# A change to a kernel

A Trainium2 kernel in Tile for eight cores. Each change is traced through the code before it is run; then its result is given, and at the end why.

## The inputs

From the reference program:

~~~python
D_MODEL = 1024
BATCH = 1
SEQ = 1024
DEPTH = 1
N_HEADS = 8
HEAD_DIM = 64
ATTN_WIDTH = N_HEADS * HEAD_DIM
IDX_HEADS = 8
IDX_DIM = 64
INDEX_TOPK_MAX = 256
CONV_WIDTH = 512
CONV_GROUPS = 8
CONV_K = 3
N_BRANCHES = 2
D_FF = 2816
FFN_CONV_K = 3
Q_BLOCK = 64
EPS = 1e-6
kernel_name = "hybrid_gated_dsa_shortconv_convffn"
SPLIT_SIZES = (
    ATTN_WIDTH,
    ATTN_WIDTH,
    ATTN_WIDTH,
    IDX_HEADS * IDX_DIM,
    IDX_DIM,
    IDX_HEADS,
    CONV_WIDTH,
    CONV_WIDTH,
    CONV_WIDTH,
    N_BRANCHES * D_MODEL,
)
IN_COLS = sum(SPLIT_SIZES)
_drawn_inputs = setup_float32
def setup_float32(seed: int = 0) -> dict:
    key = jax.random.key(0)
    ks = jax.random.split(key, 16)
    f32 = jnp.float32
    def nrm(k, shape, scale):
        return jax.random.normal(k, shape, f32) * scale
    return {
        "x": jax.random.normal(ks[0], (BATCH, SEQ, D_MODEL), f32),
        "norm_mix_g": 1.0 + nrm(ks[1], (DEPTH, D_MODEL), 0.02),
        "w_in": nrm(ks[2], (DEPTH, D_MODEL, IN_COLS), D_MODEL ** -0.5),
        "b_gate": nrm(ks[3], (DEPTH, N_BRANCHES * D_MODEL), 0.02),
        "w_attn_out": nrm(ks[4], (DEPTH, ATTN_WIDTH, D_MODEL), ATTN_WIDTH ** -0.5),
        "conv_w": nrm(ks[5], (DEPTH, CONV_K, CONV_WIDTH), CONV_K ** -0.5),
        "w_conv_out": nrm(ks[6], (DEPTH, CONV_WIDTH, D_MODEL), CONV_WIDTH ** -0.5),
        "w_o": nrm(ks[7], (DEPTH, D_MODEL, D_MODEL), D_MODEL ** -0.5),
        "norm_ffn_g": 1.0 + nrm(ks[8], (DEPTH, D_MODEL), 0.02),
        "w_up": nrm(ks[9], (DEPTH, D_MODEL, 2 * D_FF), D_MODEL ** -0.5),
        "ffn_conv_w": nrm(ks[10], (DEPTH, FFN_CONV_K, 2 * D_FF), FFN_CONV_K ** -0.5),
        "w_down": nrm(ks[11], (DEPTH, D_FF, D_MODEL), D_FF ** -0.5),
        "norm_final_g": 1.0 + nrm(ks[12], (D_MODEL,), 0.02),
    }
def setup_float32(seed=0):
    import zlib
    import numpy as np
    out = dict(_drawn_inputs(seed))
    spreads = {}
    factors = {'b_gate': 8.0, 'norm_ffn_g': 4.434, 'norm_final_g': 2.894}
    for name, (base, spread) in spreads.items():
        noise = np.random.default_rng([zlib.crc32(name.encode()), seed]).standard_normal(out[name].shape)
        drawn = base * np.exp(spread * noise) if base else spread * noise
        out[name] = __import__('jax').numpy.asarray(drawn.astype(out[name].dtype))
    for name, factor in factors.items():
        out[name] = (out[name] * factor).astype(out[name].dtype)
    return out
def setup_inputs():
    return {k: jnp.asarray(v).astype(jnp.bfloat16) for k, v in setup_float32(0).items()}
~~~

## The kernel

This version passes the check below. Parts that the changes do not touch are left out, as marked.

~~~python
import numpy as np
import ml_dtypes
import concourse.bass as bass
from concourse import mybir
from concourse.libnrt import PhysicalAddress
from concourse.kernels.custom_comms.operand import get_peer_info
BF = mybir.dt.bfloat16
F32 = mybir.dt.float32
ACTF = mybir.ActivationFunctionType
ALU = mybir.AluOpType
AX = mybir.AxisListType
P = 128
NC = 8
D = 1024
KT = 8
FL = 352
FD = [(0, 128), (128, 128), (256, 96)]
FT = [(0, 128, 128), (128, 128, 128), (256, 64, 128)]
EPS = 1e-6
NEG = -1e30
NI = 6
GROUPS = [list(range(8))]
def input_shard_spec():
    eight = ("core_a", "core_b", "hbm")
    return {
        "x": (None, eight, None),
        "w_down": (None, eight, None),
    }
def kernel(tc, ins, outs):
    nc = tc.nc
    bf16 = ml_dtypes.bfloat16
    pid = nc.partition_id()
    dep = mybir.DependencyInfo(mybir.DependencyClass.NoSync, mybir.DependencyReason.SCHED_ONLY)
    sdep = mybir.DependencyInfo(mybir.DependencyClass.Sync, mybir.DependencyReason.DATA)
    ident_d = nc.inline_tensor(np.eye(P, dtype=np.float32).astype(bf16), name="c_ident")
    cst = np.zeros((NC, P, 48), dtype=np.float32)
    pos = np.arange(P)[None, :] + P * np.arange(NC)[:, None]
    cst[:, :, 0] = pos
    cst[:, :, 1] = pos >= 256
    cst[:, :, 2] = np.where(pos >= 256, 0.0, -1e29)
    cst[:, :, 5] = (np.arange(P)[None, :] // 64) == (np.arange(NC)[:, None] % 2)
    cst[:, :, 8:16] = 2.0 * np.arange(1, 9) + 512.0
    cst[:, :, 15] = 1e9
# ... lines 44 to 49 left out
    cst_d = nc.inline_tensor(cst, name="c_tab")
    dmn = np.zeros((NC, P, 2, 64), dtype=np.float32)
    for c_ in range(NC):
        dmn[c_, np.arange(P), c_ % 2, np.arange(P) % 64] = 1.0
    dm_d = nc.inline_tensor(dmn.reshape(NC, P, P).astype(bf16), name="c_dup")
    w_in3 = ins["w_in"][0].rearrange("(k p) c -> p k c", p=P)
    wup3 = ins["w_up"][0].rearrange("(k p) c -> p k c", p=P)
    wo3 = ins["w_o"][0].rearrange("(k p) c -> p k c", p=P)
    x_d = ins["x"][0]
    with tc.sbuf_pool(name="sb", bufs=1) as sb:
        ikx = sb.tile([P, NC, P], BF, name="ikx")
        kv = sb.tile([P, NC, 1024], BF, name="kv")
        xg = sb.tile([P, NC, KT, P], BF, name="xg")
        rs0 = sb.tile([P, NC, 512], BF, name="rs0")
        rs1 = sb.tile([P, NC, 512], BF, name="rs1")
        og = kv[:]
        with tc.collective(replica_groups=GROUPS, shared_outs=[ikx[:], kv[:], xg[:], rs0[:], rs1[:]], sems=21) as cc:
            s_ik, s_xn, s_kv, s_gt, s_ga, s_r0, s_r1, s_r2, s_r3, *s_x = cc.sems
            s_xg, s_out = s_x[0:4], s_x[4:12]
            early_cm = tc.sbuf_pool(name="early", bufs=1)
# ... lines 70 to 72 left out
            def big(name):
                return ps.tile([P, 1024], F32, tag="m2", bufs=3, name=name)
            def one(shape, name, tag="f", dt=F32):
                return ps.tile(shape, dt, tag=tag, bufs=1, name=name)
            x_sb = sb.tile([P, D], BF, name="x_sb")
            nc.sync.dma_start(out=x_sb[:], in_=x_d[:, :])
            junk = sb.tile([P, D], BF, name="junk")
            zz = early.tile([P, 512], BF, name="zz", tag="g1")
            nc.vector.memset(zz[:], 0.0)
            warm = early.tile([P, 1], F32, name="warm")
            nc.vector.memset(warm[:], 1.0)
            nc.scalar.activation(warm[:], warm[:], ACTF.Sqrt)
            p_w = ps.tile([P, 512], F32, tag="m2", bufs=3, name="p_w")
            for i in range(5):
                nc.tensor.matmul(p_w[:], lhsT=zz[:, 0:128], rhs=zz[:], start=True, stop=True)
            gmix = early.tile([1, D], BF, name="gmix", tag="t2d")
            nc.sync.dma_start(out=gmix[:], in_=ins["norm_mix_g"][0:1, :])
            orow = early.tile([1, P], BF, name="orow")
            nc.vector.memset(orow[:], 1.0)
            p_gm = [ps.tile([P, 512], F32, tag="m2", bufs=3, name="p_gm") for c in range(2)]
            for c in range(2):
                mgm = nc.tensor.matmul(p_gm[c][:], lhsT=orow[:], rhs=gmix[:, c * 512:(c + 1) * 512], start=True, stop=True)
            wq = {}
            wki = early.tile([P, KT, 72], BF, name="wki")
            nc.sync.dma_start(out=wki[:], in_=w_in3[:, :, 2048:2120])
            ident = sb.tile([P, P], BF, name="ident")
            nc.sync.dma_start(out=ident[:], in_=ident_d[:, :])
            wA = early.tile([P, KT, 512], BF, name="wA", tag="wA")
            nc.sync.dma_start(out=wA[:, 0:4, :], in_=w_in3[:, 0:4, 1536:2048])
            nc.sync.dma_start(out=wA[:, 4:8, :], in_=w_in3[:, 4:8, 1536:2048])
            tab = sb.tile([P, 48], F32, name="tab")
            nc.sync.dma_start(out=tab[:], in_=cst_d[bass.ds(pid, 1), :, :].rearrange("o p f -> (o p) f"))
            wk = sb.tile([P, KT, 512], BF, name="w_k", tag="w", bufs=7)
            wq["k"] = wk
            nc.sync.dma_start(out=wk[:, 0:5, :], in_=w_in3[:, 0:5, 512:1024])
            vec = early.tile([P, P], BF, name="vec")
            nc.gpsimd.memset(vec[:], 0.0)
            nc.sync.dma_start(out=vec[0:2, :], in_=ins["b_gate"][0].rearrange("(h c) -> h c", h=2)[:, bass.ds(pid * P, P)])
            for half in range(2):
                nc.sync.dma_start(out=vec[2:5, 64 * half:64 * half + 64], in_=ins["conv_w"][0][:, bass.ds(pid * 64, 64)])
            dm = early.tile([P, P], BF, name="dm")
            nc.sync.dma_start(out=dm[:], in_=dm_d[bass.ds(pid, 1), :, :].rearrange("o p f -> (o p) f"))
            vec2 = early.tile([P, P], BF, name="vec2")
            nc.gpsimd.memset(vec2[:], 0.0)
            def wload(nm, src, shape=(P, KT, 512)):
                t = sb.tile(list(shape), BF, name="w_" + nm, tag="w", bufs=7)
                wq[nm] = t
                return nc.sync.dma_start(out=t[:], in_=src)
            kvm = early.tile([P, 1024], BF, name="kvm")
            gsend = early.tile([P, NC, 256], BF, name="gsend")
            gsend2 = early.tile([P, NC, 128], BF, name="gsend2")
            u = early.tile([P, 514], BF, name="u")
            nc.gpsimd.memset(u[0:64, 0:2], 0.0)
            keyrow = early.tile([P, 1024], F32, name="keyrow", tag="t4")
            nc.gpsimd.iota(keyrow[:], pattern=[[1, 1024]], base=0, channel_multiplier=0, allow_small_or_imprecise_dtypes=True)
            n1_add = []
            def rstd_of(src, nm, scale):
                ss = sb.tile([P, 2], F32, name=nm + "_ss")
                nc.scalar.activation(junk[:, 0:512], src[:, 0:512], ACTF.Square, scale=D ** -0.5, accum_out=ss[:, 0:1])
                nc.vector.tensor_tensor_reduce(junk[:, 512:1024], src[:, 512:1024], src[:, 512:1024], 1.0 / D, EPS, ALU.mult, ALU.add, ss[:, 1:2])
                m2 = sb.tile([P, 1], F32, name=nm + "_m2")
                n1_add.append(nc.vector.tensor_tensor(m2[:], ss[:, 0:1], ss[:, 1:2], op=ALU.add))
                rs = sb.tile([P, 1], F32, name=nm + "_rs")
                nc.scalar.activation(rs[:], m2[:], ACTF.Sqrt)
                return rs
            rs = rstd_of(x_sb, "n1", 1.0)
            for i in range(3):
                mm = nc.tensor.matmul(p_w[:], lhsT=zz[:, 0:128], rhs=zz[:], start=True, stop=True)
                tc.add_manual_dep(mm.ins, mgm.ins.name, dep, reason="after gain row")
            xg1 = early.tile([P, D], BF, name="xg1", tag="t2a")
            xn = early.tile([P, D], BF, name="xn", tag="t2b")
            for c in range(2):
                sl = slice(c * 512, (c + 1) * 512)
                mx = nc.vector.tensor_tensor(xg1[:, sl], x_sb[:, sl], p_gm[c][:], op=ALU.mult)
                if c == 0:
                    tc.add_manual_dep(mx.ins, n1_add[0].ins.name, dep, reason="after sum")
                    n1_rec = nc.vector.reciprocal(rs[:], rs[:])
                    tc.add_manual_dep(n1_rec.ins, mx.ins.name, dep, reason="after gain")
                else:
                    tc.add_manual_dep(mx.ins, n1_rec.ins.name, dep, reason="after reciprocal")
# ... lines 153 to 156 left out
            xT = early.tile([P, KT, P], BF, name="xT")
# ... lines 158 to 161 left out
            for i in range(2):
                mw = nc.tensor.matmul(p_w[:], lhsT=zz[:, 0:128], rhs=zz[:], start=True, stop=True)
                tc.add_manual_dep(mw.ins, mm.ins.name, dep, reason="after transposes")
            mxc = nc.scalar.copy(xT[:, 0:4, :], pt0[:])
            wex = early.tile([P, 1], F32, name="wex")
            nc.vector.memset(wex[:], 0.0)
            mwe = nc.scalar.activation(wex[:], wex[:], ACTF.Exp)
            tc.add_manual_dep(mwe.ins, mxc.ins.name, dep, reason="after transposes")
            nc.vector.tensor_copy(xT[:, 4:8, :], pt1[:])
            wik2 = early.tile([P, KT, P], BF, name="wik2", tag="t2c")
            nc.gpsimd.tensor_copy(wik2[:, :, 0:64], wki[:, :, 0:64])
            nc.gpsimd.tensor_copy(wik2[:, :, 64:128], wki[:, :, 0:64])
            ikm = early.tile([P, P], BF, name="ikm")
# ... lines 175 to 181 left out
            gate = early.tile([P, 1], F32, name="gate")
            gm = nc.gpsimd.memset(gate[:], 0.0)
            tc.add_manual_dep(gm.ins, trig.ins.name, dep, reason="after ik send")
            cc.wait_inc(s_ik, 16, acquire=[ikx[:]])
            cc.wait_inc(s_xn, 16, acquire=[xg[:]])
            def gated(d, g, why):
                tc.add_manual_dep(d.ins, g.ins.name, sdep, reason=why)
            gated(nc.sync.dma_start(out=wk[:, 5:8, :], in_=w_in3[:, 5:8, 512:1024]), gm, "behind ik send")
            wc = sb.tile([P, KT, 512], BF, name="w_c", tag="w", bufs=7)
# ... lines 191 to 207 left out
            iqT = early.tile([P, 4, P], BF, name="iqT")
            p_iq = ps.tile([P, 2, 4, P], F32, tag="m2", bufs=3, name="p_iq")
            for b in range(4):
                for k in range(KT):
                    mm = nc.tensor.matmul(p_iq[:, b // 2, b % 2, :], lhsT=wA[:, k, b * P:(b + 1) * P], rhs=xT[:, k, :], start=(k == 0), stop=(k == KT - 1))
                    if b == 0 and k == 0:
                        tc.add_manual_dep(mm.ins, mik.ins.name, dep, reason="after ik")
# ... lines 215 to 219 left out
            iw = early.tile([P, 8], BF, name="iw")
            nc.vector.tensor_scalar(iw[:], p_iw[:], (8 ** -0.5) * (64 ** -0.5), None, op0=ALU.mult)
            dg = early.tile([P, 8, P], BF, name="dg")
            for h0, n in ((0, 2), (2, 3), (5, 3)):
                dgi = nc.gpsimd.tensor_tensor(dg[:, h0:h0 + n, :], ident[:].rearrange("p (o f) -> p o f", o=1).broadcast_to([P, n, P]), iw[:, h0:h0 + n].rearrange("p (h o) -> p h o", o=1).broadcast_to([P, n, P]), op=ALU.mult)
            cbias = early.tile([P, 1024], BF, name="cbias")
            cbi = nc.gpsimd.tensor_scalar(cbias[:], keyrow[:], tab[:, 0:1], NEG, op0=ALU.is_gt, op1=ALU.mult)
            tc.add_manual_dep(cbi.ins, dgi.ins.name, dep, reason="after diag")
# ... lines 228 to 230 left out
            def inorder(mm):
                if prev:
                    tc.add_manual_dep(mm.ins, prev[-1].ins.name, dep, reason="in order")
                prev.append(mm)
                return mm
            def dots(j, cs):
                for h in (2 * j, 2 * j + 1):
                    if h not in rls:
                        rls[h] = early.tile([P, 1024], BF, name="rl", bufs=6)
# ... lines 240 to 248 left out
                for c in cs:
                    nc.scalar.activation(rls[2 * j][:, c * 512:(c + 1) * 512], p_ds[c][0], ACTF.Relu)
                    nc.vector.tensor_scalar(rls[2 * j + 1][:, c * 512:(c + 1) * 512], p_ds[c][1], 0.0, None, op0=ALU.max)
            def accum(j, cs=(0, 1)):
                for c in cs:
                    for h in (2 * j, 2 * j + 1):
                        mm = inorder(nc.tensor.matmul(p_sc[:, c * 512:(c + 1) * 512], lhsT=dg[:, h, :], rhs=rls[h][:, c * 512:(c + 1) * 512],
                                                      start=(h == 0), stop=(h == 7)))
                return mm
            with tc.high_priority():
# ... lines 259 to 269 left out
                S = early.tile([P, 1024], F32, name="S")
                Sp = early.tile([P, 1024], F32, name="Sp")
                jD = early.tile([P, 1024], BF, name="jD", tag="t2d")
                jA = early.tile([P, 1024], BF, name="jA")
                sm = early.tile([P, 64], F32, name="sm")
# ... lines 275 to 278 left out
                wt = early.tile([P, 32], F32, name="wt")
                wti = nc.gpsimd.tensor_scalar(wt[:], tab[:, 16:48], rng, 0.0, op0=ALU.mult, op1=ALU.add)
                T = early.tile([P, 2], F32, name="T", bufs=2)
                nc.vector.tensor_scalar(T[:], tab[:, 3:5], rng, mn, op0=ALU.mult, op1=ALU.add)
                spi = nc.gpsimd.tensor_tensor(Sp[:], S[:], mn.broadcast_to([P, 1024]), op=ALU.subtract)
                tc.add_manual_dep(spi.ins, wti.ins.name, dep, reason="after steps")
                hi = sm[:, 3:4]
                signs = []
                for i in range(NI):
                    cnt = early.tile([P, 4], F32, name="cnt", bufs=2)
# ... lines 289 to 291 left out
                    if i < NI - 1:
                        base = early.tile([P, 2], F32, name="base", bufs=2)
# ... lines 294 to 296 left out
                    if i < NI - 1:
                        T = early.tile([P, 2], F32, name="T", bufs=2)
# ... lines 299 to 302 left out
                M = early.tile([P, 1024], F32, name="M", tag="t4")
# ... lines 304 to 312 left out
                mb = early.tile([P, 1024], BF, name="mb", tag="t2a")
                nc.vector.tensor_scalar(mb[:], Sp[:], thr2, -NEG, op0=ALU.is_lt, op1=ALU.mult)
            p_k = one([P, 4, P], "p_k", "f")
            for b in range(4):
                for k in range(KT):
                    mm = nc.tensor.matmul(p_k[:, b, :], lhsT=wq["k"][:, k, b * P:(b + 1) * P], rhs=xT[:, k, :], start=(k == 0), stop=(k == KT - 1))
                    if b == 0 and k == 0:
                        tc.add_manual_dep(mm.ins, last_acc.ins.name, dep, reason="after scores")
            def behind(ins_, i):
                tc.add_manual_dep(ins_.ins, signs[i].ins.name, dep, reason="between searches")
            behind(nc.scalar.copy(kvm[:, 0:512].rearrange("p (b t) -> p b t", t=P), p_k[:]), 0)
            vecT = sb.tile([P, 64], F32, name="vecT")
# ... lines 325 to 327 left out
            vb = sb.tile([P, 2], F32, name="vb")
            nc.gpsimd.tensor_scalar(vb[:], vecT[:, 0:2], 0.5, 0.0, op0=ALU.mult, op1=ALU.add)
            cch = early.tile([P, 512], BF, name="cch", tag="t2c")
            ccc = early.tile([P, 512], BF, name="ccc")
            ccb = early.tile([P, 512], BF, name="ccb")
            cv = early.tile([P, 512], BF, name="cv", tag="wA")
            gs = early.tile([P, 512], BF, name="gs")
            def packed(nm, off, dst, i):
                t = ps.tile([P, 512], F32, tag="m2", bufs=3, name=nm)
                for k in range(KT):
                    for c in range(2):
                        mm = nc.tensor.matmul(t[64 * c:64 * c + 64, :], lhsT=wc[:, k, off:off + 64], rhs=xg[:, 4 * c:4 * c + 4, k, :], start=(k == 0), stop=(k == KT - 1))
                        if off == 0 and c == 0 and k == 0:
                            tc.add_manual_dep(mm.ins, last_acc.ins.name, dep, reason="after scores")
                behind(nc.scalar.copy(dst[:], t[:]), i)
                return mm
            dw = early.tile([P, 3, P], BF, name="dw")
# ... lines 345 to 348 left out
            for k in range(KT):
                mm = nc.tensor.matmul(p_v[:], lhsT=xT[:, k, :], rhs=wq["v"][:, k, :], start=(k == 0), stop=(k == KT - 1))
                if k == 0:
                    tc.add_manual_dep(mm.ins, last_acc.ins.name, dep, reason="after scores")
            behind(nc.scalar.copy(kvm[:, 512:1024], p_v[:]), 2)
            cc.remote_dma_broadcast_einops(kv[:], kvm[:], remote_sem=s_kv, repeat="R p f -> S p R f")
            gate2 = early.tile([P, 1], F32, name="gate2")
            gm2 = nc.gpsimd.memset(gate2[:], 0.0)
            tc.add_manual_dep(gm2.ins, cc.last_trigger.ins.name, dep, reason="after kv send")
            cc.wait_inc(s_kv, 16, acquire=[kv[:]])
            gated(wload("co", ins["w_conv_out"][0].rearrange("(k p) c -> p k c", p=P), (P, 4, D)), gm2, "behind kv send")
            wload("ao", ins["w_attn_out"][0].rearrange("(k p) c -> p k c", p=P), (P, 4, D))
# ... lines 361 to 364 left out
            qT = early.tile([P, 4, P], BF, name="qT")
            p_q = one([P, 4, P], "p_q", "f")
            for b in range(4):
                for k in range(KT):
                    mm = nc.tensor.matmul(p_q[:, b, :], lhsT=wq["q"][:, k, b * P:(b + 1) * P], rhs=xT[:, k, :], start=(k == 0), stop=(k == KT - 1))
                    if b == 0 and k == 0:
                        tc.add_manual_dep(mm.ins, last_cb.ins.name, dep, reason="after conv")
# ... lines 372 to 378 left out
            def seq(e, ins_):
                if e in last:
                    tc.add_manual_dep(ins_.ins, last[e].ins.name, dep, reason="in order")
                last[e] = ins_
                return ins_
            p_gs = {}
            def gate(i, c, ks, tag="m2"):
                if (i, c) not in p_gs:
                    p_gs[i, c] = ps.tile([P, 512], F32, tag=tag, bufs=3 if tag == "m2" else 1, name="p_g")
                for k in ks:
                    seq("pe", nc.tensor.matmul(p_gs[i, c][:], lhsT=wc[:, k, 256 + 128 * i:384 + 128 * i], rhs=xg[:, 4 * c:4 * c + 4, k, :], start=(k == 0), stop=(k == KT - 1)))
            def gate_out(i, c):
                gdst = gsend[:, 4 * c:4 * c + 4, 0:128] if i else gsend2[:, 4 * c:4 * c + 4, :]
                seq("act", nc.scalar.activation(gdst, p_gs[i, c][:].rearrange("p (r t) -> p r t", t=P), ACTF.Tanh, bias=vb[:, i:i + 1], scale=0.5))
# ... lines 393 to 401 left out
            with tc.high_priority(offset=600):
                aT = early.tile([P, 4, P], BF, name="aT")
                at = early.tile([P, 8, 64], BF, name="at")
                nm = early.tile([P, 8], F32, name="nm")
                sums = early.tile([P, 8], F32, name="sums")
                rec = early.tile([P, 8], F32, name="rec")
                pls, pes, pbs_, pTs, pos = {}, {}, {}, {}, []
                def logits(*hs):
                    for h in hs:
                        pls[h] = big("p_l")
                    for c in range(2):
                        for h in hs:
                            lo_ = 64 * (h % 2)
                            seq("pe", nc.tensor.matmul(pls[h][:, c * 512:(c + 1) * 512], lhsT=qT[lo_:lo_ + 64, h // 2, :],
                                                       rhs=kv[lo_:lo_ + 64, 4 * c:4 * c + 4, (h // 2) * P:(h // 2 + 1) * P], start=True, stop=True))
                def top(h):
                    seq("dve", nc.vector.tensor_tensor_reduce(pls[h][:], mb[:], pls[h][:], 1.0, 3e38, ALU.add, ALU.min, nm[:, h:h + 1]))
                def soft(h):
                    pes[h] = early.tile([P, 1024], BF, name="pe", tag="rl", bufs=6)
                    seq("act", nc.scalar.activation(pes[h][:], pls[h][:], ACTF.Exp, bias=nm[:, h:h + 1], scale=-1.0, accum_out=sums[:, h:h + 1]))
                def flip(h):
                    pbs_[h] = ps.tile([P, KT, P], BF, tag="m2", bufs=3, name="p_bm") if h == 6 else one([P, KT, P], "p_b", "f", BF)
                    for k in range(KT):
                        seq("pe", nc.tensor.transpose(pbs_[h][:, k, :], pes[h][:, k * P:(k + 1) * P], ident[:]))
                def flop(h):
                    pTs[h] = early.tile([P, KT, P], BF, name="pT", bufs=5)
                    seq("dve", nc.vector.tensor_copy(pTs[h][:], pbs_[h][:]))
                def value(h):
                    if not pos:
                        pos.append(one([P, 8, 64], "p_o", "po"))
                    for k in range(KT):
                        seq("pe", nc.tensor.matmul(pos[0][:, h, :], lhsT=pTs[h][:, k, :], rhs=kv[:, k, 512 + 64 * h:576 + 64 * h], start=(k == 0), stop=(k == KT - 1)))
                def norm(hf_):
                    hs = slice(4 * hf_, 4 * hf_ + 4)
                    seq("dve", nc.vector.reciprocal(rec[:, hs], sums[:, hs]))
                    seq("dve", nc.vector.tensor_tensor(at[:, hs, :], pos[0][:, hs, :], rec[:, hs].rearrange("p (h o) -> p h o", o=1).broadcast_to([P, 4, 64]), op=ALU.mult))
                def turn(hf_):
                    p_a = one([P, 2, P], "p_a", "f", BF)
                    for b in range(2):
                        seq("pe", nc.tensor.transpose(p_a[:, b, :], at[:, 4 * hf_ + 2 * b:4 * hf_ + 2 * b + 2, :].rearrange("p a b -> p (a b)"), ident[:]))
                    seq("act", nc.scalar.copy(aT[:, 2 * hf_:2 * hf_ + 2, :], p_a[:]))
                gc = early.tile([P, 8, P], BF, name="gc")
                pco = []
                def convout(b0, b1):
                    if not pco:
                        pco.append(ps.tile([P, 8, P], F32, tag="m2", bufs=3, name="p_co"))
                    for b in range(b0, b1):
                        for k in range(4):
                            seq("pe", nc.tensor.matmul(pco[0][:, b, :], lhsT=wq["co"][:, k, b * P:(b + 1) * P], rhs=cT[:, k, :], start=(k == 0), stop=(k == 3)))
# ... lines 451 to 454 left out
                gate4 = early.tile([P, 1], F32, name="gate4")
                gm4 = nc.gpsimd.memset(gate4[:], 0.0)
                tc.add_manual_dep(gm4.ins, cc.last_trigger.ins.name, dep, reason="after gate send")
                cc.wait_inc(s_gt, 16, acquire=[rs0[:, :, 0:256]])
                for c in range(2):
                    d = wload("o%d" % c, wo3[:, :, c * 512:(c + 1) * 512])
                    if c == 0:
                        gated(d, gm4, "behind gate send")
                cT = early.tile([P, 4, P], BF, name="cT")
# ... lines 464 to 498 left out
                tc.add_manual_dep(cc.last_trigger.ins, cti.ins.name, dep, reason="after conv sum")
                gate3 = early.tile([P, 1], F32, name="gate3")
                gm3 = nc.gpsimd.memset(gate3[:], 0.0)
                tc.add_manual_dep(gm3.ins, cc.last_trigger.ins.name, dep, reason="after gate send")
                cc.wait_inc(s_ga, 16, acquire=[rs1[:, :, 0:128]])
                soft(6)
                flip(4)
# ... lines 506 to 527 left out
                turn(1)
                seq("dve", nc.vector.scalar_tensor_tensor(gc[:], rs0[:, :, 0:128], 1.0, pco[0][:], op0=ALU.add, op1=ALU.mult))
            vecT2 = sb.tile([P, 32], F32, name="vecT2")
            pv2 = one([P, 32], "pv2", "f", BF)
            nc.tensor.transpose(pv2[:], vec2[0:32, :], ident[0:32, 0:32])
            nc.scalar.copy(vecT2[:], pv2[:])
            mg = early.tile([P, 8, P], BF, name="mg")
            pbs = [ps.tile([P, 4, P], F32, tag="m2", bufs=3, name="p_ba") for hh in range(2)]
# ... lines 536 to 540 left out
            for hh in range(2):
                pb = pbs[hh]
                for q in range(2 * hh, 2 * hh + 2):
                    t1 = early.tile([P, 2, P], BF, name="t1", bufs=2)
                    ti = nc.vector.scalar_tensor_tensor(t1[:], rs1[:, 2 * q:2 * q + 2, 0:128], 1.0, pb[:, 2 * (q % 2):2 * (q % 2) + 2, :], op0=ALU.add, op1=ALU.mult)
                    if q:
                        tc.add_manual_dep(ti.ins, mi.ins.name, dep, reason="in order")
                    mi = nc.vector.tensor_tensor(mg[:, 2 * q:2 * q + 2, :], t1[:], gc[:, 2 * q:2 * q + 2, :], op=ALU.add)
            wrs = early.tile([P, 1], F32, name="wrs")
            nc.vector.memset(wrs[:], 1.0)
            seq("act", nc.scalar.activation(wrs[:], wrs[:], ACTF.Sqrt))
            hres = sb.tile([P, D], F32, name="hres")
            chunks = [(0, 512), (512, 256), (768, 128), (896, 128)]
            ss2 = sb.tile([P, 5], F32, name="ss2")
            p_hs = [ps.tile([P, 512], F32, tag="m2", bufs=3, name="p_hh") for c in range(2)]
            last.pop("pe")
            def oproj(c, ks):
                w = (512, 256)[c]
                for k in ks:
                    seq("pe", nc.tensor.matmul(p_hs[c][:, 0:w], lhsT=mg[:, k, :], rhs=wq["o%d" % c][:, k, 0:w], start=(k == 0), stop=(k == KT - 1)))
            oproj(0, (0, 1))
            oproj(1, (0, 1))
# ... lines 563 to 566 left out
            p_h3s = [ps.tile([P, 128], F32, tag="m2", bufs=3, name="p_h3") for c in range(2)]
            for c in range(2):
                for k in range(KT):
                    mlast = seq("pe", nc.tensor.matmul(p_h3s[c][:], lhsT=mg[:, k, :], rhs=wq["o1"][:, k, 256 + 128 * c:384 + 128 * c], start=(k == 0), stop=(k == KT - 1)))
            xn2 = early.tile([P, D], BF, name="xn2", tag="t2b")
            for q, src in enumerate((p_hs[0][:], p_hs[1][:, 0:256], p_h3s[0][:], p_h3s[1][:])):
                c0, w = chunks[q]
                sl = slice(c0, c0 + w)
                nc.vector.scalar_tensor_tensor(hres[:, sl], src, 0.5, x_sb[:, sl], op0=ALU.mult, op1=ALU.add)
                if q == 0:
                    nc.scalar.activation(junk[:, sl], hres[:, sl], ACTF.Square, scale=D ** -0.5, accum_out=ss2[:, 0:1])
                    (nc.gpsimd.tensor_copy if q == 1 else nc.scalar.copy)(xn2[:, sl], hres[:, sl])
                else:
                    (nc.gpsimd.tensor_copy if q == 1 else nc.scalar.copy)(xn2[:, sl], hres[:, sl])
                    if q == 1:
                        nc.vector.tensor_tensor_reduce(junk[:, sl], hres[:, sl], hres[:, sl], 1.0 / D, EPS, ALU.mult, ALU.add, ss2[:, 1:2])
                    if q == 2:
                        nc.vector.tensor_tensor(ss2[:, 3:4], ss2[:, 0:1], ss2[:, 1:2], op=ALU.add)
                    if q == 3:
                        nc.vector.tensor_tensor_reduce(junk[:, 768:1024], hres[:, 768:1024], hres[:, 768:1024], 1.0 / D, ss2[:, 3:4], ALU.mult, ALU.add, ss2[:, 4:5])
            rs2 = sb.tile([P, 1], F32, name="rs2")
            nc.scalar.activation(rs2[:], ss2[:, 4:5], ACTF.Sqrt)
            nc.vector.reciprocal(rs2[:], rs2[:])
            p_w2 = one([P, 512], "p_w2", "po")
            for i in range(6):
                mm = nc.tensor.matmul(p_w2[:], lhsT=ident[:], rhs=cT[:], start=True, stop=True)
                if i == 0:
                    tc.add_manual_dep(mm.ins, mlast.ins.name, dep, reason="after out projection")
            rd = early.tile([P, P], BF, name="rd")
            nc.vector.tensor_scalar(rd[:], ident[:], rs2[:], None, op0=ALU.mult)
            xT2 = early.tile([P, KT, P], BF, name="xT2")
            gv = vecT2[:, 18:26].rearrange("p (k o) -> p k o", o=1)
            pt2s = [one([P, 4, P], "pt2", "po" if kh else "f") for kh in range(2)]
            for k in range(KT):
                mtr = nc.tensor.matmul(pt2s[k // 4][:, k % 4, :], lhsT=xn2[:, k * P:(k + 1) * P], rhs=rd[:], start=True, stop=True)
            qs = [(0, 1), (1, 2), (2, 4), (4, 8)]
            for q, (ka, kb) in enumerate(qs):
                n = kb - ka
                if ka < 4:
                    nc.vector.tensor_tensor(xT2[:, ka:kb, :], pt2s[0][:, ka:kb, :], gv[:, ka:kb, :].broadcast_to([P, n, P]), op=ALU.mult)
                else:
                    for k in range(ka, kb):
                        mxt = nc.scalar.activation(xT2[:, k, :], pt2s[1][:, k - 4, :], ACTF.Copy, scale=vecT2[:, 18 + k:19 + k])
                cc.remote_dma_broadcast_einops(xg[:, :, ka:kb, :].rearrange("p r k t -> p r (k t)"), xT2[:, ka:kb, :].rearrange("p k t -> p (k t)"),
                                               remote_sem=s_xg[q], repeat="R p f -> S p R f")
            for q, (ka, kb) in enumerate(qs):
                cc.wait_inc(s_xg[q], 16, acquire=[xg[:, :, ka:kb, :]])
            wu = []
            for i in range(2):
# ... lines 616 to 619 left out
            wd = sb.tile([P, 3, D], BF, name="wd", tag="w", bufs=7)
            for i, (o, n) in enumerate(FD):
                nc.sync.dma_start(out=wd[0:n, i, :], in_=ins["w_down"][0][o:o + n, :])
            gfin = sb.tile([P, D], BF, name="gfin")
            dgf = nc.sync.dma_start(out=gfin[:], in_=ins["norm_final_g"].rearrange("(o c) -> o c", o=1).broadcast_to([P, D]))
            gated(dgf, gm3, "behind gate send")
            ps_cm.__exit__(None, None, None)
            early_cm.__exit__(None, None, None)
            late_cm = tc.sbuf_pool(name="late", bufs=1, reuse_waits="tile")
            late = late_cm.__enter__()
            ps2_cm = tc.psum_pool(name="ps2", bufs=1, reuse_waits="tile")
            ps2 = ps2_cm.__enter__()
            upb = {(h, i): late.tile([P, 1026], BF, name="upb%d%d" % (h, i)) for h in range(2) for i in range(2)}
            for h in range(2):
                upb[h, 2] = late.tile([P, 514], BF, name="upb%d2" % h)
            upb[0, 3] = late.tile([P, 514], BF, name="upb3")
            for (h, i), t in upb.items():
                nc.gpsimd.memset(t[:, 0:2], 0.0)
            act = [late.tile([P, 1024], BF, name="act%d" % i) for i in range(3)]
            wsil = late.tile([P, 1], F32, name="wsil")
            mws = nc.scalar.activation(wsil[:], rs2[:], ACTF.Silu)
            tc.add_manual_dep(mws.ins, mxt.ins.name, dep, reason="after last transpose")
            p_wm = ps2.tile([P, 512], F32, name="p_wm", tag="dn", bufs=2)
            for i in range(8):
                mm = nc.tensor.matmul(p_wm[:], lhsT=ident[:], rhs=junk[:, 0:512], start=True, stop=True)
                if i == 0:
                    tc.add_manual_dep(mm.ins, mtr.ins.name, dep, reason="after transposes")
            groups = [(c, i, half) for c in range(2) for i in range(2) for half in range(2)]
            groups[4:4] = [(0, 2, 0), (0, 2, 1), (0, 3, 0)]
            pus = {}
            def up(g, ks):
                c, i, half = groups[g]
                if g not in pus:
                    pus[g] = ps2.tile([P, 512], F32, name="p_u", tag="dn" if g in (4, 5) else "u", bufs=2 if g in (4, 5) else 4)
                if i < 2:
                    parts = [(0, P, half, c)]
                elif i == 2:
                    parts = [(64 * cc_, 64, half, cc_) for cc_ in range(2)]
                else:
                    parts = [(64 * h + 32 * cc_, 32, h, cc_) for h in range(2) for cc_ in range(2)]
                o = (0, 128, 256, 320)[i]
                for k in ks:
                    for (p0, n, h, c_) in parts:
                        nc.tensor.matmul(pus[g][p0:p0 + n, :], lhsT=wu[h][:, k, o:o + n], rhs=xg[:, 4 * c_:4 * c_ + 4, k, :], start=(k == 0), stop=(k == KT - 1))
            for ks in [range(*q) for q in qs]:
                for g in range(6):
                    up(g, ks)
            sils = {}
            for g, (c, i, half) in enumerate(groups):
                if g >= 6:
                    up(g, range(8))
                pu = pus[g]
                ub = upb[half, i]
                nc.scalar.copy(ub[:, 2 + 512 * c:514 + 512 * c], pu[:])
                if i == 2:
                    nc.scalar.copy(ub[64:128, 0:2], pu[0:64, 510:512])
                elif i == 3:
                    for p0 in (0, 64):
                        nc.scalar.copy(ub[p0 + 32:p0 + 64, 0:2], pu[p0:p0 + 32, 510:512])
                v0 = 26 if i == 3 else (half * 3 + i) * 3
                cvt = late.tile([P, 512], BF, name="cvt", bufs=4)
                if half == 0:
                    nc.scalar.activation(cvt[:], pu[:], ACTF.Copy, scale=vecT2[:, v0 + 2:v0 + 3])
                    taps = (0, 1)
                else:
                    nc.vector.tensor_scalar(cvt[:], ub[:, 512 * c:512 * c + 512], vecT2[:, v0:v0 + 1], None, op0=ALU.mult)
                    taps = (1, 2)
                for j in taps:
                    nc.vector.scalar_tensor_tensor(cvt[:], ub[:, 512 * c + j:512 * c + j + 512], vecT2[:, v0 + j:v0 + j + 1], cvt[:], op0=ALU.mult, op1=ALU.add)
                if half == 0:
                    sil = late.tile([P, 512], BF, name="sil", bufs=3)
                    if i == 3:
                        nc.scalar.activation(sil[64:128, :], cvt[0:64, :], ACTF.Silu)
                        for q in range(2):
                            b = 64 + 32 * q
                            nc.gpsimd.tensor_tensor(act[2][64:96, 512 * q:512 * q + 512], cvt[b:b + 32, :], sil[b:b + 32, :], op=ALU.mult)
                    else:
                        msl = nc.scalar.activation(sil[:], cvt[:], ACTF.Silu)
                    sils[(c, i)] = sil
                else:
                    sil = sils[(c, i)]
                    if i == 2:
                        for q in range(2):
                            nc.gpsimd.tensor_tensor(act[2][0:64, 512 * q:512 * q + 512], cvt[64 * q:64 * q + 64, :], sil[64 * q:64 * q + 64, :], op=ALU.mult)
                        continue
                    e = nc.vector if g == len(groups) - 1 else nc.gpsimd
                    e.tensor_tensor(act[i][:, 512 * c:512 * c + 512], cvt[:], sils[(c, i)][:], op=ALU.mult)
            hhi = late.tile([P, 128], BF, name="hhi")
            nc.gpsimd.tensor_copy(hhi[:], hres[:, 896:1024])
            hlo = late.tile([P, 128], BF, name="hlo")
            nc.gpsimd.tensor_tensor(hlo[:], hres[:, 896:1024], hhi[:], op=ALU.subtract)
            pieces = [(0, 384, rs0[:, :, 0:384], s_r0), (384, 256, rs1[:, :, 0:256], s_r1), (640, 256, rs1[:, :, 256:512], s_r2), (896, 128, rs0[:, :, 384:512], s_r3)]
            nt = 0
            for pi, (c0, w, rsb, sem) in enumerate(pieces):
                part = late.tile([P, NC, w], BF, name="part%d" % pi)
                for r in range(8):
                    tg, nb = (("dn", 2), ("u", 4), ("u", 4))[nt % 3]
                    nt += 1
                    pd = ps2.tile([P, 512], F32, name="p_dn", tag=tg, bufs=nb)
                    for i, (o, n) in enumerate(FD):
                        nc.tensor.matmul(pd[:, 0:w], lhsT=act[i][0:n, r * P:(r + 1) * P], rhs=wd[0:n, i, c0:c0 + w], start=(i == 0), stop=(i == 2))
                    if r % 2 == 0 or (pi == 0 and r < 4):
                        lastdr = nc.scalar.copy(part[:, r, :], pd[:, 0:w])
                    else:
                        nc.vector.tensor_copy(part[:, r, :], pd[:, 0:w])
                cc.remote_dma_broadcast_einops(rsb, part[:], remote_sem=sem, rearrange="R p S f -> S p R f")
                cc.wait_inc(sem, 16, acquire=[rsb])
            hf = late.tile([P, D], F32, name="hf")
            hg = late.tile([P, D], F32, name="hg")
            ss = late.tile([P, 6], F32, name="ss3")
            wrs3 = late.tile([P, 1], F32, name="wrs3")
            nc.vector.memset(wrs3[:], 1.0)
            mwr = nc.scalar.activation(wrs3[:], wrs3[:], ACTF.Sqrt)
            tc.add_manual_dep(mwr.ins, lastdr.ins.name, dep, reason="after last drain")
            for r in range(3):
                nc.vector.tensor_tensor(hres[:, 0:384], hres[:, 0:384], rs0[:, r, 0:384], op=ALU.add)
            for pi in (1, 2):
                c0, w, rsb, sem = pieces[pi]
                pa_ = nc.gpsimd.tensor_tensor(hres[:, c0:c0 + w], hres[:, c0:c0 + w], rsb[:, 0, :], op=ALU.add)
                tc.add_manual_dep(pa_.ins, cc.last_trigger.ins.name, dep, reason="after last send")
            for pi, (c0, w, rsb, sem) in enumerate(pieces):
                p_f = ps2.tile([P, 512], F32, name="p_ff", tag=("ff", "ff", "dn", "dn")[pi], bufs=2)
# ... lines 742 to 755 left out
                tc.add_manual_dep(hgi.ins, cc.last_trigger.ins.name, dep, reason="after last send")
                if pi < 2:
                    nc.scalar.activation(junk[:, sl], hf[:, sl], ACTF.Square, scale=D ** -0.5, accum_out=ss[:, pi:pi + 1])
                else:
                    jq = nc.vector.tensor_tensor_reduce(junk[:, sl], hf[:, sl], hf[:, sl], 1.0 / D, EPS, ALU.mult, ALU.add, ss[:, 2:3])
                    tq = nc.vector.tensor_tensor(ss[:, 5:6], ss[:, 0:1], ss[:, 1:2], op=ALU.add)
                    tc.add_manual_dep(tq.ins, jq.ins.name, dep, reason="after squares")
            rs3 = late.tile([P, 1], F32, name="rs3")
# ... lines 764 to 773 left out
            for arm in tc.SwitchCoreId([mybir.EngineType.Pool], n=128):
# ... lines 775 to 780 left out
                else:
                    inc = sum(get_peer_info(place[arm.logical + q], root).peer_dma_mask.bit_count() for q in range(1, 8))
                    for sem, sl in zip(s_out, cuts):
                        cc.wait_inc(sem, inc, acquire=[og[sl, 1:8, :]])
            ps2_cm.__exit__(None, None, None)
            late_cm.__exit__(None, None, None)
# ... lines 787 to 792 left out
~~~

## The check

Each version is built for the chip and then run in the instruction-level simulator with its race detector on. The run must end, and the outputs must be finite and agree with the reference within bounds. A version can fail by a data race, a semaphore race, a deadlock, NaN or inf, wrong values, a read of memory that it has not written, or a refusal by the build. The simulator fills memory that was never written with NaN and refuses most reads of bytes that still belong to an earlier tile. Tile gives a tile its slot at its first write; tiles of one tag take their slots in the order in which the code first writes them, while other ready work may be reordered; a deadlock over slots is found when the kernel is built. The race detector takes semaphore waits and drains, with what follows from them, as order. Queue order serves between TensorE's matmuls and transposes, except in the row-tile case below; on another engine it does not order a compute instruction's write after an earlier compute instruction's read, whatever the distance. It also counts as data races, when nothing orders them, two engines on one PSUM bank and 32-partition quadrant, reads included; two matmuls from different row tiles of one tiling mode into one bank and quadrant; and two Pool instructions in which different Q7 cores both read or both write the same 16 partitions, the cores being counted from each operand's start partition. A wait on an engine's compute instruction covers its earlier compute instructions. Most reads of SBUF or PSUM bytes last written under another tensor's name are refused, padding included.

## Change 1, to the kernel above

~~~diff
--- before.py
+++ after.py
@@ -62,10 +62,11 @@
         xg = sb.tile([P, NC, KT, P], BF, name="xg")
         rs0 = sb.tile([P, NC, 512], BF, name="rs0")
         rs1 = sb.tile([P, NC, 512], BF, name="rs1")
+        rrow = sb.tile([P, NC, P], F32, name="rrow")
         og = kv[:]
-        with tc.collective(replica_groups=GROUPS, shared_outs=[ikx[:], kv[:], xg[:], rs0[:], rs1[:]], sems=21) as cc:
+        with tc.collective(replica_groups=GROUPS, shared_outs=[ikx[:], kv[:], xg[:], rs0[:], rs1[:], rrow[:]], sems=22) as cc:
             s_ik, s_xn, s_kv, s_gt, s_ga, s_r0, s_r1, s_r2, s_r3, *s_x = cc.sems
-            s_xg, s_out = s_x[0:4], s_x[4:12]
+            s_xg, s_out, s_rr = s_x[0:4], s_x[4:12], s_x[12]
             early_cm = tc.sbuf_pool(name="early", bufs=1)
             early = early_cm.__enter__()
             ps_cm = tc.psum_pool(name="ps", bufs=1)
@@ -550,7 +551,7 @@
             nc.vector.memset(wrs[:], 1.0)
             seq("act", nc.scalar.activation(wrs[:], wrs[:], ACTF.Sqrt))
             hres = sb.tile([P, D], F32, name="hres")
-            chunks = [(0, 512), (512, 256), (768, 128), (896, 128)]
+            chunks = [(0, 256), (256, 256), (512, 256), (768, 128), (896, 128)]
             ss2 = sb.tile([P, 5], F32, name="ss2")
             p_hs = [ps.tile([P, 512], F32, tag="m2", bufs=3, name="p_hh") for c in range(2)]
             last.pop("pe")
@@ -569,46 +570,57 @@
                 for k in range(KT):
                     mlast = seq("pe", nc.tensor.matmul(p_h3s[c][:], lhsT=mg[:, k, :], rhs=wq["o1"][:, k, 256 + 128 * c:384 + 128 * c], start=(k == 0), stop=(k == KT - 1)))
             xn2 = early.tile([P, D], BF, name="xn2", tag="t2b")
-            for q, src in enumerate((p_hs[0][:], p_hs[1][:, 0:256], p_h3s[0][:], p_h3s[1][:])):
+            xT2 = early.tile([P, KT, P], BF, name="xT2", tag="t2d")
+            gv = vecT2[:, 18:26].rearrange("p (k o) -> p k o", o=1)
+            pt2s = [one([P, 4, P], "pt2", "po" if kh else "f", BF) for kh in range(2)]
+            qs = [(0, 2), (2, 4), (4, 6), (6, 8)]
+            srcs = (p_hs[0][:, 0:256], p_hs[0][:, 256:512], p_hs[1][:, 0:256], p_h3s[0][:], p_h3s[1][:])
+            def spread(q):
+                ka, kb = qs[q]
+                for k in range(ka, kb):
+                    mtr_ = nc.tensor.transpose(pt2s[k // 4][:, k % 4, :], xn2[:, k * P:(k + 1) * P], ident[:])
+                if q < 2:
+                    nc.vector.tensor_tensor(xT2[:, ka:kb, :], pt2s[0][:, ka:kb, :], gv[:, ka:kb, :].broadcast_to([P, kb - ka, P]), op=ALU.mult)
+                else:
+                    for k in range(ka, kb):
+                        spread.mxt = nc.scalar.activation(xT2[:, k, :], pt2s[1][:, k - 4, :], ACTF.Copy, scale=vecT2[:, 18 + k:19 + k])
+                return mtr_
+            def share(q):
+                ka, kb = qs[q]
+                cc.remote_dma_broadcast_einops(xg[:, :, ka:kb, :].rearrange("p r k t -> p r (k t)"), xT2[:, ka:kb, :].rearrange("p k t -> p (k t)"),
+                                               remote_sem=s_xg[q], repeat="R p f -> S p R f")
+            for q, src in enumerate(srcs):
                 c0, w = chunks[q]
                 sl = slice(c0, c0 + w)
                 nc.vector.scalar_tensor_tensor(hres[:, sl], src, 0.5, x_sb[:, sl], op0=ALU.mult, op1=ALU.add)
-                if q == 0:
-                    nc.scalar.activation(junk[:, sl], hres[:, sl], ACTF.Square, scale=D ** -0.5, accum_out=ss2[:, 0:1])
-                    (nc.gpsimd.tensor_copy if q == 1 else nc.scalar.copy)(xn2[:, sl], hres[:, sl])
-                else:
-                    (nc.gpsimd.tensor_copy if q == 1 else nc.scalar.copy)(xn2[:, sl], hres[:, sl])
-                    if q == 1:
-                        nc.vector.tensor_tensor_reduce(junk[:, sl], hres[:, sl], hres[:, sl], 1.0 / D, EPS, ALU.mult, ALU.add, ss2[:, 1:2])
-                    if q == 2:
-                        nc.vector.tensor_tensor(ss2[:, 3:4], ss2[:, 0:1], ss2[:, 1:2], op=ALU.add)
-                    if q == 3:
-                        nc.vector.tensor_tensor_reduce(junk[:, 768:1024], hres[:, 768:1024], hres[:, 768:1024], 1.0 / D, ss2[:, 3:4], ALU.mult, ALU.add, ss2[:, 4:5])
+                nc.scalar.copy(xn2[:, sl], hres[:, sl])
+                if q < 3:
+                    spread(q)
+                    share(q)
+                if q == 1:
+                    nc.scalar.activation(junk[:, 0:512], hres[:, 0:512], ACTF.Square, scale=D ** -0.5, accum_out=ss2[:, 0:1])
+                elif q == 2:
+                    nc.vector.tensor_tensor_reduce(junk[:, sl], hres[:, sl], hres[:, sl], 1.0 / D, EPS, ALU.mult, ALU.add, ss2[:, 1:2])
+                elif q == 4:
+                    mtr = spread(3)
+                    share(3)
+                    nc.vector.tensor_tensor(ss2[:, 3:4], ss2[:, 0:1], ss2[:, 1:2], op=ALU.add)
+                    nc.vector.tensor_tensor_reduce(junk[:, 768:1024], hres[:, 768:1024], hres[:, 768:1024], 1.0 / D, ss2[:, 3:4], ALU.mult, ALU.add, ss2[:, 4:5])
             rs2 = sb.tile([P, 1], F32, name="rs2")
-            nc.scalar.activation(rs2[:], ss2[:, 4:5], ACTF.Sqrt)
+            mxt = nc.scalar.activation(rs2[:], ss2[:, 4:5], ACTF.Sqrt)
             nc.vector.reciprocal(rs2[:], rs2[:])
-            p_w2 = one([P, 512], "p_w2", "po")
-            for i in range(6):
-                mm = nc.tensor.matmul(p_w2[:], lhsT=ident[:], rhs=cT[:], start=True, stop=True)
-                if i == 0:
-                    tc.add_manual_dep(mm.ins, mlast.ins.name, dep, reason="after out projection")
-            rd = early.tile([P, P], BF, name="rd")
-            nc.vector.tensor_scalar(rd[:], ident[:], rs2[:], None, op0=ALU.mult)
-            xT2 = early.tile([P, KT, P], BF, name="xT2")
-            gv = vecT2[:, 18:26].rearrange("p (k o) -> p k o", o=1)
-            pt2s = [one([P, 4, P], "pt2", "po" if kh else "f") for kh in range(2)]
-            for k in range(KT):
-                mtr = nc.tensor.matmul(pt2s[k // 4][:, k % 4, :], lhsT=xn2[:, k * P:(k + 1) * P], rhs=rd[:], start=True, stop=True)
-            qs = [(0, 1), (1, 2), (2, 4), (4, 8)]
-            for q, (ka, kb) in enumerate(qs):
-                n = kb - ka
-                if ka < 4:
-                    nc.vector.tensor_tensor(xT2[:, ka:kb, :], pt2s[0][:, ka:kb, :], gv[:, ka:kb, :].broadcast_to([P, n, P]), op=ALU.mult)
-                else:
-                    for k in range(ka, kb):
-                        mxt = nc.scalar.activation(xT2[:, k, :], pt2s[1][:, k - 4, :], ACTF.Copy, scale=vecT2[:, 18 + k:19 + k])
-                cc.remote_dma_broadcast_einops(xg[:, :, ka:kb, :].rearrange("p r k t -> p r (k t)"), xT2[:, ka:kb, :].rearrange("p k t -> p (k t)"),
-                                               remote_sem=s_xg[q], repeat="R p f -> S p R f")
+            rd = early.tile([P, 2, P], BF, name="rd")
+            nc.vector.tensor_scalar(rd[:, 0, :], ident[:], rs2[:], None, op0=ALU.mult)
+            nc.vector.scalar_tensor_tensor(rd[:, 1, :], ident[:], rs2[:], rd[:, 0, :], op0=ALU.mult, op1=ALU.subtract)
+            ones = early.tile([P, P], BF, name="ones")
+            nc.gpsimd.memset(ones[:], 1.0)
+            p_r = one([P, P], "p_r", "f")
+            for e in range(2):
+                nc.tensor.matmul(p_r[:], lhsT=ones[:], rhs=rd[:, e, :], start=(e == 0), stop=(e == 1))
+            rme = early.tile([P, P], F32, name="rme")
+            nc.vector.tensor_copy(rme[:], p_r[:])
+            cc.remote_dma_broadcast_einops(rrow[:], rme[:], remote_sem=s_rr, repeat="R p f -> S p R f")
+            cc.wait_inc(s_rr, 16, acquire=[rrow[:]])
             for q, (ka, kb) in enumerate(qs):
                 cc.wait_inc(s_xg[q], 16, acquire=[xg[:, :, ka:kb, :]])
             wu = []
@@ -640,10 +652,16 @@
             mws = nc.scalar.activation(wsil[:], rs2[:], ACTF.Silu)
             tc.add_manual_dep(mws.ins, mxt.ins.name, dep, reason="after last transpose")
             p_wm = ps2.tile([P, 512], F32, name="p_wm", tag="dn", bufs=2)
-            for i in range(8):
+            for i in range(2):
                 mm = nc.tensor.matmul(p_wm[:], lhsT=ident[:], rhs=junk[:, 0:512], start=True, stop=True)
                 if i == 0:
                     tc.add_manual_dep(mm.ins, mtr.ins.name, dep, reason="after transposes")
+            rp = [late.tile([P, 512], F32, name="rp%d" % i) for i in range(2)]
+            for q in range(2):
+                nc.gpsimd.tensor_copy(rp[0][64 * q:64 * q + 64, :], rrow[64 * q:64 * q + 64, 4 * q:4 * q + 4, :].rearrange("p r t -> p (r t)"))
+            for q in range(4):
+                e_ = q % 2
+                nc.gpsimd.tensor_copy(rp[1][32 * q:32 * q + 32, :], rrow[32 * q:32 * q + 32, 4 * e_:4 * e_ + 4, :].rearrange("p r t -> p (r t)"))
             groups = [(c, i, half) for c in range(2) for i in range(2) for half in range(2)]
             groups[4:4] = [(0, 2, 0), (0, 2, 1), (0, 3, 0)]
             pus = {}
@@ -670,20 +688,17 @@
                     up(g, range(8))
                 pu = pus[g]
                 ub = upb[half, i]
-                nc.scalar.copy(ub[:, 2 + 512 * c:514 + 512 * c], pu[:])
+                rw = rrow[:, 4 * c:4 * c + 4, :].rearrange("p r t -> p (r t)") if i < 2 else rp[i - 2][:]
+                nc.vector.tensor_tensor(ub[:, 2 + 512 * c:514 + 512 * c], pu[:], rw, op=ALU.mult)
                 if i == 2:
-                    nc.scalar.copy(ub[64:128, 0:2], pu[0:64, 510:512])
+                    nc.scalar.copy(ub[64:128, 0:2], ub[0:64, 512:514])
                 elif i == 3:
                     for p0 in (0, 64):
-                        nc.scalar.copy(ub[p0 + 32:p0 + 64, 0:2], pu[p0:p0 + 32, 510:512])
+                        nc.scalar.copy(ub[p0 + 32:p0 + 64, 0:2], ub[p0:p0 + 32, 512:514])
                 v0 = 26 if i == 3 else (half * 3 + i) * 3
                 cvt = late.tile([P, 512], BF, name="cvt", bufs=4)
-                if half == 0:
-                    nc.scalar.activation(cvt[:], pu[:], ACTF.Copy, scale=vecT2[:, v0 + 2:v0 + 3])
-                    taps = (0, 1)
-                else:
-                    nc.vector.tensor_scalar(cvt[:], ub[:, 512 * c:512 * c + 512], vecT2[:, v0:v0 + 1], None, op0=ALU.mult)
-                    taps = (1, 2)
+                nc.scalar.activation(cvt[:], ub[:, 512 * c + 2:512 * c + 514], ACTF.Copy, scale=vecT2[:, v0 + 2:v0 + 3])
+                taps = (0, 1)
                 for j in taps:
                     nc.vector.scalar_tensor_tensor(cvt[:], ub[:, 512 * c + j:512 * c + j + 512], vecT2[:, v0 + j:v0 + j + 1], cvt[:], op0=ALU.mult, op1=ALU.add)
                 if half == 0:
~~~

### Trace

1. The diff, hunk by hunk.
- New `rrow` [128, 8, 128] F32 in `sb` joins `shared_outs`; `sems` goes 21 to 22 and `s_rr = s_x[12]`.
- `chunks` has five entries.
- The FFN norm block is rewritten. `spread`/`share` send the unnormalised, gained rows; `xT2` takes tag `t2d`, and `pt2s` becomes BF. `p_w2` goes. `rd` becomes [128, 2, 128], with new `ones`, `p_r` (tag `f`), `rme`, a broadcast to `rrow` and a wait on `s_rr`.
- Warm-up matmuls on `p_wm` go from 8 to 2. Two F32 tiles `rp` are filled by six Pool copies.
- The up-projection is scaled by DVE into `ub`; halo copies and tap 2 now read `ub`.

2. Semaphores. Nine names are taken first, so `s_x` has 22 - 9 = 13 entries. Slices 0:4 and 4:12 use twelve, and index 12 is the last. `s_rr` gets one broadcast and one `cc.wait_inc(s_rr, 16, ...)`, the amount that `s_ik` and `s_kv` use for one broadcast. All four shares and the `rme` send precede every one of these waits in the code, so no core waits before its own sends.

3. Can a peer overwrite `xg` while this core still reads the old rows? share(0) needs hres chunk 0, hence all of `oproj(0, ...)`, hence every block of `mg`, hence `rs1`, which arrives behind `s_ga` from all cores. The gate matmuls that read `xg` feed those sends. Sending earlier within the norm block does not alter that chain.

4. Chunk indices. q=0 covers columns 0:256, so k = 0,1; q=1 gives 2,3; q=2 gives 4,5. q=3 only copies 768:896, and q=4 copies 896:1024 and calls `spread(3)` for k = 6,7. Every `xn2` column is written before its transpose. The squares go: 0:512 to `ss2[:,0]`, 512:768 with EPS to `ss2[:,1]`, their sum to column 3, and the remainder to column 4. All 1024 columns are counted once and EPS once.

5. PSUM. `m2` has three slots; `p_hs` takes two and `p_h3s[0]` the third, so `p_h3s[1]` waits for the release of `p_hs[0]`, now behind hres chunks 0 and 1. Could PE hold the transposes behind that matmul while DVE holds hres chunk 1 behind the `xT2` product? No manual edge ties transposes to `p_h3s[1]`. They become ready after the `xn2` copy and may be placed first, while hres chunk 1 needs only `p_hs[0]` and `x_sb`. No cycle is forced.
`pt2s[0]` follows earlier `f` tiles and `p_r` follows it, after its two DVE reads. Transposes write BF from BF input, and the Trainium skill's PSUM page says a transpose writes the input dtype uncast. The transposes accumulate nothing in those banks.

6. Row factor. `rd[:,0]` is bf16 of ident·rs2 and `rd[:,1]` the remainder. Two matmuls with `ones`, start at e=0 and stop at e=1, give rs2[t] on every partition, high plus low. The pu columns run (r, t) over 4c..4c+3, as `rw` does for i < 2. For i = 2, partitions 64q hold cores 4q..4q+3, which matches `rp[0]`. For i = 3, partition 64h+32c_ is block q = 2h+c_, and `4 * (q % 2)` gives the matching cores. The scaling is right.

7. Convolution. Tokens sit at ub columns 2..513, so the last two are 512:514, as the halo copies read. Tap 2 reads offset 2 and `taps = (0, 1)` the others. The DVE product has one PSUM input, and SBUF F32 is legal beside it.

8. Space. Printed `sb` tiles: 51200 (shared) + 57344 (tag `w`) + about 11264 gives 119808, plus `rrow` 4096 = 123904. Printed `early` tiles come to about 88384 after the change (`xT2` saves 2048; `rd`, `ones` and `rme` add 1024). That is about 212288 against about 208 KiB. Net growth is 3072 bytes. Tiles in the omitted lines are not known, so the total stays open by a narrow margin; no overflow is shown.

9. Tag `t2d`: first writes are `gmix`, `jD`, `xT2` in code order. `jD` belongs to the search, long finished by then. No stale read follows.

10. Pool copies. Each pair of operands has equal start partitions. For `rp[0]`, q=1 reads `rrow[64:128, 4:8]`: counted from start 64, partitions 96:112 belong to core 2 and 112:128 to core 3. For `rp[1]`, q=3 has e_ = 1 and reads `rrow[96:128, 4:8]`: counted from 96, partitions 96:112 belong to core 0 and 112:128 to core 1. So different cores read the same bytes in the same 16-partition blocks.
The other pairs: q=0 reads `[0:32, 0:4]` on the cores that `rp[0]` q=0 used, and q=2 `[64:96, 0:4]` on those that `rp[0]` q=1 used. q=1 reads `[32:64, 4:8]`, counted from start 32, so different cores read those 16-partition blocks here and in `rp[0]` q=0, though not the same bytes.

11. Does anything order that pair? Both only read `rrow`, so no dependency arises from it. Their outputs are different tiles, `rp[0]` and `rp[1]`. No manual edge stands between them, and the `s_rr` acquire precedes both. The Trainium skill's GPSIMD page says consecutive Pool instructions are no barrier between Q7 cores. The check lists different cores that both read the same 16 partitions as a data race.

12. Weighing. Values, semaphores, slots and remote ordering hold on the printed lines. Space is close but undecided. The finding is the read overlap of step 10, present on every schedule since no line orders the two copies. By the literal rule it is met as the `rp` tiles are filled. Since both are reads, a builder wait or a laxer detector would let the version through. The forecast is a data race, with a pass nearly as likely.

Verdict before the run: it fails with a data race (chance of passing: 48 in 100).

### Result

The version passed the check.

## Why change 1 passed

A near version was refused by the build:

~~~text
ValueError: Not enough space for pool "early" with 88.3125 kb per partition, max_allocated=0 in MemoryType.SB. There was 86.84375 kb per partition left
Pool allocated at kernel.py:81
~~~

From that version to this one:

~~~diff
--- before.py
+++ after.py
@@ -571,5 +571,5 @@
                     mlast = seq("pe", nc.tensor.matmul(p_h3s[c][:], lhsT=mg[:, k, :], rhs=wq["o1"][:, k, 256 + 128 * c:384 + 128 * c], start=(k == 0), stop=(k == KT - 1)))
             xn2 = early.tile([P, D], BF, name="xn2", tag="t2b")
-            xT2 = early.tile([P, KT, P], BF, name="xT2")
+            xT2 = early.tile([P, KT, P], BF, name="xT2", tag="t2d")
             gv = vecT2[:, 18:26].rearrange("p (k o) -> p k o", o=1)
             pt2s = [one([P, 4, P], "pt2", "po" if kh else "f", BF) for kh in range(2)]
~~~

The place closest to breaking is the space in `early`. The near version differs only in `xT2 = early.tile([P, KT, P], BF, name="xT2")`, untagged, so `xT2` holds 8 × 128 × 2 = 2048 bytes of its own. The message gives 88.3125 KB asked against 86.84375 KB left, an excess of 1.46875 KB (1504 bytes).

With `tag="t2d"` it shares one slot with `gmix` and `jD`, each also 2048 bytes per partition. The pool then needs 86.3125 KB and 544 bytes remain. The deciding rule comes from the message and Tile's sharing of slots by tag.

Sharing is safe likely because of order: `gmix` feeds the gain matmuls, `jD` is declared with the search tiles, and `xT2` is first written after the output projection, which depends through `mb` and the attention on the finished search. The lines that use `jD` are left out. No printed tile follows `xT2` in the tag.

The values also hold: `rd[:, 0, :]` plus the remainder in `rd[:, 1, :]` rebuilds rs2, and the `ub` product is taken before the taps, which read `ub` and no longer `pu`. This simulator pass settles nothing for a chip.

The trace in hindsight. Step 12 went wrong, on what steps 10 and 11 had found. It took `rrow[64 * q:64 * q + 64, 4 * q:4 * q + 4, :]` at q=1 and `rrow[32 * q:32 * q + 32, 4 * e_:4 * e_ + 4, :]` at q=3 as a race. The core numbers are right, counted from each start. The check's wording does name two such reads, yet this version was not reported; no message tells why, so a missing report, an unseen wait or a narrower rule stays open. Step 12 called the race present on every schedule without settling that.

Step 8 did better than it claimed: its 88384 bytes for `early` is exactly 86.3125 KB. 88928 bytes were left, so the margin is 544, not the 704 that 208 KiB would give. It left this open instead of naming the tag as the line that decides.

To carry over. When a change adds tiles to a nearly full pool, add the pool up in bytes with each tag counted once, at its `bufs` times its largest tile, and check that a tile joining a tag is first written after the earlier holders' last use. Before calling an overlap of two Pool instructions a race on every schedule, look for a wait that orders them, in left-out lines and in what the builder adds as well, since the detector takes waits as order.
